# A change to a kernel

A Trainium2 kernel in Tile for eight cores. Each change is traced through the code before it is run; then its result is given, and at the end why.

## The inputs

From the reference program:

~~~python
D_MODEL = 1024
BATCH = 1
SEQ = 256
DEPTH = 2
N_MOD = 6
CONV_CH = 512
CONV_WIDTH = 31
N_HEADS = 8
HEAD_DIM = 64
ATTN_W = N_HEADS * HEAD_DIM
IDX_HEADS = 8
IDX_DIM = 32
TOPK_MAX = 256
Q_BLOCK = 128
ROPE_THETA = 10000.0
INDEX_SCALE = (IDX_DIM ** -0.5) * (IDX_HEADS ** -0.5)
N_BRANCH = 2
N_GROUPS = 4
EXPERTS_PER_GROUP = 8
N_EXPERTS = N_GROUPS * EXPERTS_PER_GROUP
TOP_K_INNER = 2
D_EXPERT = 256
EPS = 1e-6
IN_SIZES = (CONV_CH, CONV_CH, ATTN_W, HEAD_DIM, HEAD_DIM, IDX_HEADS * IDX_DIM, IDX_DIM, IDX_HEADS, N_BRANCH * D_MODEL)
N_IN = 2 * CONV_CH + ATTN_W + 2 * HEAD_DIM + IDX_HEADS * IDX_DIM + IDX_DIM + IDX_HEADS + N_BRANCH * D_MODEL
kernel_name = "hybrid_conformer_dsa_hmoe_adaln"
_drawn_inputs = setup_float32
def setup_float32(seed: int = 0) -> dict:
    key = jax.random.key(0)
    ks = jax.random.split(key, 32)
    f32 = jnp.float32
    def nrm(k, shape, scale):
        return jax.random.normal(k, shape, f32) * scale
    D = D_MODEL
    return {
        "x": nrm(ks[0], (BATCH, SEQ, D), 1.0),
        "c": nrm(ks[1], (BATCH, D), 1.0),
        "w_ada": nrm(ks[2], (DEPTH, D, N_MOD * D), 0.5 * D ** -0.5),
        "b_ada": nrm(ks[3], (DEPTH, N_MOD * D), 0.02),
        "g_norm1": 1.0 + nrm(ks[4], (DEPTH, D), 0.02),
        "w_in": nrm(ks[5], (DEPTH, D, N_IN), D ** -0.5),
        "q_norm_g": 1.0 + nrm(ks[6], (DEPTH, HEAD_DIM), 0.02),
        "k_norm_g": 1.0 + nrm(ks[7], (DEPTH, HEAD_DIM), 0.02),
        "conv_w": nrm(ks[8], (DEPTH, CONV_WIDTH, CONV_CH), CONV_WIDTH ** -0.5),
        "conv_b": nrm(ks[9], (DEPTH, CONV_CH), 0.02),
        "conv_ln_g": 1.0 + nrm(ks[10], (DEPTH, CONV_CH), 0.02),
        "conv_ln_b": nrm(ks[11], (DEPTH, CONV_CH), 0.02),
        "w_conv_out": nrm(ks[12], (DEPTH, CONV_CH, D), CONV_CH ** -0.5),
        "b_conv_out": nrm(ks[13], (DEPTH, D), 0.02),
        "w_attn_out": nrm(ks[14], (DEPTH, ATTN_W, D), ATTN_W ** -0.5),
        "w_out": nrm(ks[15], (DEPTH, D, D), D ** -0.5),
        "g_norm2": 1.0 + nrm(ks[16], (DEPTH, D), 0.02),
        "w_group": nrm(ks[17], (DEPTH, D, N_GROUPS), D ** -0.5),
        "b_group": nrm(ks[18], (DEPTH, N_GROUPS), 0.01),
        "w_router": nrm(ks[19], (DEPTH, D, N_EXPERTS), D ** -0.5),
        "b_router": nrm(ks[20], (DEPTH, N_EXPERTS), 0.01),
        "w_gate": nrm(ks[21], (DEPTH, N_EXPERTS, D, D_EXPERT), D ** -0.5),
        "w_up": nrm(ks[22], (DEPTH, N_EXPERTS, D, D_EXPERT), D ** -0.5),
        "w_down": nrm(ks[23], (DEPTH, N_EXPERTS, D_EXPERT, D), D_EXPERT ** -0.5),
    }
def setup_float32(seed=0):
    import zlib
    import numpy as np
    out = dict(_drawn_inputs(seed))
    spreads = {}
    factors = {'g_norm1': 5.105,
     'q_norm_g': 8.0,
     'k_norm_g': 8.0,
     'conv_b': 6.818,
     'conv_ln_g': 5.895,
     'conv_ln_b': 8.0,
     'b_conv_out': 8.0,
     'g_norm2': 3.167,
     'b_group': 8.0,
     'b_router': 6.659}
    for name, (base, spread) in spreads.items():
        noise = np.random.default_rng([zlib.crc32(name.encode()), seed]).standard_normal(out[name].shape)
        drawn = base * np.exp(spread * noise) if base else spread * noise
        out[name] = __import__('jax').numpy.asarray(drawn.astype(out[name].dtype))
    for name, factor in factors.items():
        out[name] = (out[name] * factor).astype(out[name].dtype)
    return out
def setup_inputs():
    return {k: jnp.asarray(v).astype(jnp.bfloat16) for k, v in setup_float32(0).items()}
~~~

## The kernel

This version passes the check below. Parts that the changes do not touch are left out, as marked.

~~~python
import numpy as np
import concourse.bass as bass
from concourse import mybir
F32 = mybir.dt.float32
BF = mybir.dt.bfloat16
F16 = mybir.dt.float16
AF = mybir.ActivationFunctionType
ALU = mybir.AluOpType
AX = mybir.AxisListType
G8 = [list(range(8))]
ALL = ("core_a", "core_b", "hbm")
BIG = 1e30
REPL = -3e38
EPS = 1e-6
def input_shard_spec():
    return {
        "x": (None, ALL, None),
        "w_ada": (None, None, ALL),
        "b_ada": (None, ALL),
        "conv_w": (None, None, ALL),
        "conv_b": (None, ALL),
        "w_conv_out": (None, None, ALL),
# ... lines 23 to 28 left out
def _tables():
    def rope(dim):
        inv = (np.float32(10000.0) ** (-np.arange(0, dim, 2, dtype=np.float32) / np.float32(dim))).astype(np.float32)
        ang = np.arange(256, dtype=np.float32)[:, None] * inv[None, :]
        c, s = np.cos(ang).astype(np.float32).T, np.sin(ang).astype(np.float32).T
        rep = 128 // dim
        return np.tile(np.concatenate([c, c], 0), (rep, 1)), np.tile(np.concatenate([s, s], 0), (rep, 1))
    def perm(dim):
        m = np.zeros((128, 128), np.float32)
        h = dim // 2
        for b in range(0, 128, dim):
            for i in range(h):
                m[b + i + h, b + i] = -1.0
                m[b + i, b + i + h] = 1.0
        return m
# ... lines 44 to 51 left out
    cf = np.concatenate([ident, blk, perm(64), perm(32), selj, mask2, mask4, c64, s64, c32, s32], 1)
# ... lines 53 to 62 left out
    cb = np.concatenate([idb, id2, rep, oh.reshape(128, 512)], 1)
    import ml_dtypes
    return cf.astype(np.float32), own.astype(np.float32), causal, cb.astype(ml_dtypes.bfloat16)
def kernel(tc, ins, outs):
    nc = tc.nc
    V, S, PE, GP, SP = nc.vector, nc.scalar, nc.tensor, nc.gpsimd, nc.sync
    cf_np, own_np, causal_np, cb_np = _tables()
    cf_d = nc.inline_tensor(cf_np, name="ctab_f")
    own_d = nc.inline_tensor(own_np, name="ctab_own")
    cau_d = nc.inline_tensor(causal_np, name="ctab_causal")
    cb_d = nc.inline_tensor(cb_np, name="ctab_b")
    pid = SP.partition_id()
    from contextlib import ExitStack
    with ExitStack() as es:
        cst = es.enter_context(tc.sbuf_pool(name="cst", bufs=1))
        wp = es.enter_context(tc.sbuf_pool(name="wp", bufs=2))
        wp1 = es.enter_context(tc.sbuf_pool(name="wp1", bufs=1))
# ... lines 80 to 83 left out
        class Act:
            keep = {"x", "qb", "kro", "vt", "tg", "mc", "maddb", "cau", "ho", "h2", "iqb", "ikoa", "kroa", "x1"}
            def tile(self, shape, dt, name=None, tag=None, bufs=None):
                n = int(np.prod(shape[1:])) * (4 if dt == F32 else 2)
                if tag is None or tag in self.keep or n < 128:
                    return pool_a.tile(shape, dt, name=name, tag=tag or name, bufs=bufs or 1)
                cls, nb = (("r1k", 14) if n <= 1024 else ("r2k", 5) if n <= 2048 else ("r4k", 1) if tag == "dg" else ("r8k", 4))
                return pool_a.tile(shape, dt, name=name, tag=cls, bufs=nb)
        pool_a = act
        act = Act()
        def pt(shape, dt=F32, name="pst"):
            return ps.tile(shape, dt, name=name, tag="ps")
        rows1 = cst.tile([52, 128], BF, name="rows1")
        SP.dma_start(out=rows1[0:8, :], in_=ins["c"][0, :].rearrange("(r p) -> r p", p=128))
        xrow = cst.tile([32, 1024], BF, name="xrow")
        SP.dma_start(out=xrow[:], in_=ins["x"][0, :, :])
        SP.dma_start(out=rows1[8:24, :], in_=ins["g_norm1"][:, :].rearrange("l (r p) -> (l r) p", p=128))
        SP.dma_start(out=rows1[24:40, :], in_=ins["g_norm2"][:, :].rearrange("l (r p) -> (l r) p", p=128))
        SP.dma_start(out=rows1[40:52, :], in_=ins["b_ada"][:, :].rearrange("l (r p) -> (l r) p", p=128))
        cb = cst.tile([128, cb_np.shape[1]], BF, name="cb")
        SP.dma_start(out=cb[:], in_=cb_d[:, :])
        identb = cb[:, 0:128]
        id2 = cb[:, 128:192]
        rep = cb[0:32, 192:320]
        oh = cb[0:4, 320:832].rearrange("p (e m) -> p e m", e=4)
        w_ada = {}
        def load_ada(l):
            t = wp1.tile([128, 8, 768], BF, name="w_ada", tag="w_ada")
            for hh in range(2):
                SP.dma_start(out=t[:, 4 * hh:4 * hh + 4, :], in_=ins["w_ada"][l, 512 * hh:512 * hh + 512, :].rearrange("(c p) n -> p c n", p=128))
            w_ada[l] = t
        load_ada(0)
        cf = cst.tile([128, cf_np.shape[1]], F32, name="cf")
        SP.dma_start(out=cf[:], in_=cf_d[:, :])
        ident, blk, perm64, perm32 = (cf[:, 128 * i:128 * i + 128] for i in range(4))
        selj, mask2, mask4 = cf[:, 512:544], cf[:, 544:546], cf[:, 546:550]
        c64, s64, c32, s32 = (cf[:, 550 + 256 * i:550 + 256 * i + 256] for i in range(4))
        own = cst.tile([128, 4, 32], F32, name="own")
        SP.dma_start(out=own[:], in_=own_d[bass.ds(pid, 1), :, :, :].rearrange("o p a t -> p (o a) t"))
        cau = cst.tile([32, 256], F32, name="cau")
        SP.dma_start(out=cau[:], in_=cau_d[bass.ds(pid, 1), :, :].rearrange("o q s -> (o q) s"))
        rows2 = cst.tile([98, 128], BF, name="rows2")
        for hh in range(2):
            cs = slice(64 * hh, 64 * hh + 64)
            SP.dma_start(out=rows2[0:16, cs], in_=ins["conv_ln_g"][:, :].rearrange("l (r p) -> (l r) p", p=64))
            SP.dma_start(out=rows2[16:32, cs], in_=ins["conv_ln_b"][:, :].rearrange("l (r p) -> (l r) p", p=64))
            SP.dma_start(out=rows2[32:94, cs], in_=ins["conv_w"][:, :, :].rearrange("l r p -> (l r) p"))
            SP.dma_start(out=rows2[94:96, cs], in_=ins["q_norm_g"][:, :])
            SP.dma_start(out=rows2[96:98, cs], in_=ins["k_norm_g"][:, :])
        brow = cst.tile([1, 2, 64 + 128 + 36], BF, name="brow")
        SP.dma_start(out=brow[:, :, 0:64], in_=ins["conv_b"][:, :].unsqueeze(0))
        SP.dma_start(out=brow[:, :, 64:192], in_=ins["b_conv_out"][:, :].unsqueeze(0))
        SP.dma_start(out=brow[:, :, 192:196], in_=ins["b_group"][:, :].unsqueeze(0))
        SP.dma_start(out=brow[:, :, 196:228], in_=ins["b_router"][:, :].unsqueeze(0))
        onesb = cst.tile([1, 256], BF, name="onesb")
        V.memset(onesb[:], 1.0)
        onesD = cst.tile([128, 128], F32, name="onesD")
        V.memset(onesD[:], 1.0 / 1024)
        onesC = cst.tile([64, 64], F32, name="onesC")
        V.memset(onesC[:], 1.0 / 512)
        epst = cst.tile([128, 1], F32, name="epst")
        V.memset(epst[:], EPS)
        W = {}
        def load_w(l):
            d = {}
            wi = ins["w_in"]
            def kc(ap):
                return ap.rearrange("(c p) n -> p c n", p=128)
            qkvi = wp1.tile([128, 8, 936], BF, name="w_qkvi", tag="w_qkvi")
            for hh in range(2):
                SP.dma_start(out=qkvi[:, 4 * hh:4 * hh + 4, :], in_=kc(wi[l, 512 * hh:512 * hh + 512, 1024:1960]))
            ab = wp.tile([128, 8, 2, 64], BF, name="w_ab", tag="w_ab")
            SP.dma_start(out=ab[:, :, 0, :], in_=kc(wi[l, :, bass.ds(pid * 64, 64)]))
            SP.dma_start(out=ab[:, :, 1, :], in_=kc(wi[l, :, bass.ds(pid * 64 + 512, 64)]))
            gt = wp.tile([128, 8, 2, 128], BF, name="w_gt", tag="w_gt")
            SP.dma_start(out=gt[:, :, 0, :], in_=kc(wi[l, :, bass.ds(pid * 128 + 1960, 128)]))
            SP.dma_start(out=gt[:, :, 1, :], in_=kc(wi[l, :, bass.ds(pid * 128 + 2984, 128)]))
            co = wp.tile([64, 8, 128], BF, name="w_co", tag="w_co")
            SP.dma_start(out=co[:], in_=ins["w_conv_out"][l, :, :].rearrange("(b p) n -> p b n", p=64))
            ao = wp.tile([64, 8, 128], BF, name="w_ao", tag="w_ao")
            SP.dma_start(out=ao[:], in_=ins["w_attn_out"][l, :, :].rearrange("(b p) n -> p b n", p=64))
            rt = wp.tile([128, 8, 36], BF, name="w_rt", tag="w_rt")
            SP.dma_start(out=rt[:, :, 0:4], in_=kc(ins["w_group"][l, :, :]))
            SP.dma_start(out=rt[:, :, 4:36], in_=kc(ins["w_router"][l, :, :]))
            wo = wp1.tile([128, 8, 1024], BF, name="w_o", tag="w_o")
            for hh in range(2):
                SP.dma_start(out=wo[:, 4 * hh:4 * hh + 4, :], in_=kc(ins["w_out"][l, 512 * hh:512 * hh + 512, :]))
            kk = wp1.tile([128, 8, 2, 64], BF, name="w_kk", tag="w_kk")
            GP.tensor_copy(out=kk[:], in_=qkvi[:, :, 512:576].unsqueeze(2).broadcast_to([128, 8, 2, 64]))
            ik = wp1.tile([128, 8, 4, 32], BF, name="w_ik", tag="w_ik")
            GP.tensor_copy(out=ik[:], in_=qkvi[:, :, 896:928].unsqueeze(2).broadcast_to([128, 8, 4, 32]))
            W[l] = dict(qkvi=qkvi, ab=ab, gt=gt, co=co, ao=ao, rt=rt, wo=wo, kk=kk, ik=ik)
        def load_e(l, e):
            g = moe.tile([128, 8, 256], BF, name="w_g", tag="w_g")
            SP.dma_start(out=g[:], in_=ins["w_gate"][l, e, :, :].rearrange("(c p) n -> p c n", p=128))
            u = moe.tile([128, 8, 256], BF, name="w_u", tag="w_u")
            SP.dma_start(out=u[:], in_=ins["w_up"][l, e, :, :].rearrange("(c p) n -> p c n", p=128))
            d = moe.tile([128, 2, 1024], BF, name="w_d", tag="w_d")
            SP.dma_start(out=d[:], in_=ins["w_down"][l, e, :, :].rearrange("(c p) n -> p c n", p=128))
            return g, u, d
        def xchg(out, in_, kind, pat):
            with tc.collective(replica_groups=G8, shared_outs=[out[:]], sems=1) as cc:
                (recv,) = cc.sems
                n = cc.remote_dma_broadcast_einops(out[:], in_[:], remote_sem=recv, **{kind: pat})
                cc.wait_inc(recv, n, acquire=[out[:]])
        def rsq(dst, src):
            y0 = act.tile(list(dst.shape), F32, name="rsy", tag="rsy")
            S.activation(y0[:], src[:], AF.Sqrt, bias=epst[:dst.shape[0]])
            V.reciprocal(out=dst[:], in_=y0[:])
        def split(hi, lo, src):
            V.tensor_copy(out=hi, in_=src)
            V.tensor_tensor(out=lo, in0=src, in1=hi, op=ALU.subtract)
        p1 = pt([128, 52])
        PE.matmul(p1[:], lhsT=rows1[:], rhs=identb[0:52, 0:52], start=True, stop=True)
        col1 = cst.tile([128, 52], F32, name="col1")
        V.tensor_copy(out=col1[:], in_=p1[:])
# ... lines 200 to 203 left out
        th = act.tile([128, 8], F32, name="c_th")
        S.activation(th[:], ccol, AF.Tanh, scale=0.5)
        sc = act.tile([128, 8], F32, name="c_s")
        V.scalar_tensor_tensor(out=sc[:], in0=th[:], scalar=1.0, in1=ccol, op0=ALU.add, op1=ALU.mult)
        sc2 = act.tile([128, 8], F32, name="c_s2")
        V.tensor_scalar(out=sc2[:], in0=sc[:], scalar1=0.5, scalar2=None, op0=ALU.mult)
        chl = cst.tile([128, 8, 2], F16, name="chl")
        split(chl[:, :, 0], chl[:, :, 1], sc2[:])
        moda = {}
        def ada(l):
            pm = pt([128, 6, 2])
            for m in range(6):
                for k in range(8):
                    PE.matmul(pm[:, m, :], lhsT=w_ada[l][:, k, 128 * m:128 * m + 128], rhs=chl[:, k, :], start=k == 0, stop=k == 7)
            mo = cst.tile([128, 6], F32, name=f"modo{l}")
            V.tensor_reduce(out=mo[:], in_=pm[:], axis=AX.X, op=ALU.add)
            mo2 = cst.tile([128, 6], F32, name=f"modp{l}")
            V.tensor_tensor(out=mo2[:], in0=mo[:], in1=bacol[l], op=ALU.add)
            ma = cst.tile([128, 8, 6], F32, name=f"moda{l}")
            xchg(ma, mo2, "repeat", "R p f -> S p R f")
            moda[l] = ma[:].rearrange("p r i -> p (r i)")
        ada(0)
        load_w(0)
        load_ada(1)
# ... lines 228 to 230 left out
        x = act.tile([128, 8, 32], F32, name="x", tag="x", bufs=2)
        V.tensor_copy(out=x[:], in_=px[:])
        p2 = pt([128, 98])
        PE.matmul(p2[:], lhsT=rows2[:], rhs=identb[0:98, 0:98], start=True, stop=True)
        col2 = cst.tile([128, 98], F32, name="col2")
        V.tensor_copy(out=col2[:], in_=p2[:])
        col2b = cst.tile([128, 62], BF, name="col2b")
        V.tensor_scalar(out=col2b[:], in0=p2[:, 32:94], scalar1=0.5, scalar2=None, op0=ALU.mult)
        lnh = cst.tile([64, 32], F32, name="lnh")
        V.tensor_scalar(out=lnh[:], in0=col2[0:64, 0:32], scalar1=0.5, scalar2=None, op0=ALU.mult)
        exq = {(0, e): load_e(0, e) for e in range(4)}
        def norm_h(x, gcol, l, jshift, jscale, nm):
            sq = act.tile([128, 8, 32], F32, name="sq", tag="sq")
            V.tensor_tensor(out=sq[:], in0=x[:], in1=x[:], op=ALU.mult)
            rd = act.tile([128, 32], F32, name="rd", tag="rd")
            V.tensor_reduce(out=rd[:], in_=sq[:].rearrange("p c t -> p t c"), axis=AX.X, op=ALU.add)
            pr = pt([128, 32])
            PE.matmul(pr[:], lhsT=onesD[:], rhs=rd[:], start=True, stop=True)
            rs = act.tile([128, 32], F32, name="rs", tag="rs")
            rsq(rs, pr)
            A = act.tile([128, 8], F32, name="A", tag="A")
            V.scalar_tensor_tensor(out=A[:], in0=moda[l][:, 8 * jscale:8 * jscale + 8], scalar=1.0, in1=gcol, op0=ALU.add, op1=ALU.mult)
            t1 = act.tile([128, 8, 32], F32, name="t1", tag="t1")
            V.tensor_tensor(out=t1[:], in0=x[:], in1=rs[:].unsqueeze(1).broadcast_to([128, 8, 32]), op=ALU.mult)
            t2 = act.tile([128, 8, 32], F32, name="t2", tag="t2")
            V.tensor_tensor(out=t2[:], in0=t1[:], in1=A[:].unsqueeze(2).broadcast_to([128, 8, 32]), op=ALU.mult)
            t3 = act.tile([128, 8, 32], F32, name="t3", tag="t3")
            V.tensor_tensor(out=t3[:], in0=t2[:], in1=moda[l][:, 8 * jshift:8 * jshift + 8].unsqueeze(2).broadcast_to([128, 8, 32]), op=ALU.add)
            ho = act.tile([128, 2, 8, 32], F16, name=nm, tag=nm)
            split(ho[:, 0, :, :], ho[:, 1, :, :].bitcast(BF), t3[:])
            return ho
        for l in range(2):
            w = W[l]
            ho = norm_h(x, g1col[l], l, 0, 1, "ho")
            ha = act.tile([128, 8, 2, 8, 32], F16, name="ha", tag="ha")
            xchg(ha, ho, "repeat", "R p h c t -> S p R h c t")
            def hloc(k, v):
                a = ho[:, v, k, :]
                return a if v == 0 else a.bitcast(BF)
            def hall(k, v):
                a = ha[:, :, v, k, :]
                return a if v == 0 else a.bitcast(BF)
            KV = [(k, v) for k in range(8) for v in range(2)]
# ... lines 274 to 277 left out
            q0 = act.tile([128, 4, 32], F32, name="q0", tag="q0")
            V.tensor_scalar(out=q0[:], in0=pq[:], scalar1=col2[:, 94 + l:95 + l], scalar2=None, op0=ALU.mult)
            qs = act.tile([128, 4, 32], F32, name="qs", tag="qs")
# ... lines 281 to 285 left out
            iq0 = act.tile([128, 2, 32], F32, name="iq0", tag="iq0")
            V.tensor_copy(out=iq0[:], in_=piq[:])
            hr4 = act.tile([128, 2, 8, 4, 32], F16, name="hr4", tag="hr4")
# ... lines 289 to 294 left out
            iw8 = act.tile([128, 2, 4], F32, name="iw8", tag="iw8")
            V.tensor_tensor(out=iw8[:], in0=piw[:].rearrange("p (t j) -> p t j", j=4), in1=mask4.unsqueeze(1).broadcast_to([128, 2, 4]), op=ALU.mult)
            iw = act.tile([128, 2], F32, name="iw", tag="iw")
            V.tensor_reduce(out=iw[:], in_=iw8[:], axis=AX.X, op=ALU.add)
            def rope(src, n, perm, cosb, sinb, nm):
                pr = pt([128, n])
                PE.matmul(pr[:], lhsT=perm, rhs=src, start=True, stop=True)
                a = act.tile([128, n], F32, name=nm + "a", tag=nm + "a")
                b = act.tile([128, n], F32, name=nm + "b", tag=nm + "b")
                V.tensor_tensor(out=a[:], in0=src, in1=cosb, op=ALU.mult)
                sh = [128, n // 32, 32] if len(cosb.shape) == 3 else [128, n]
                prv = pr[:].rearrange("p (a t) -> p a t", t=32) if len(sh) == 3 else pr[:]
                bv = b[:].rearrange("p (a t) -> p a t", t=32) if len(sh) == 3 else b[:]
                V.tensor_tensor(out=bv, in0=prv, in1=sinb, op=ALU.mult)
                V.tensor_tensor(out=a[:], in0=a[:], in1=b[:], op=ALU.add)
                return a
            def rope_own(src, m, perm, ci, nm):
                pr = pt([128, m, 32])
                PE.matmul(pr[:], lhsT=perm, rhs=src, start=True, stop=True)
                a = act.tile([128, m, 32], F32, name=nm + "a", tag=nm + "a")
                b = act.tile([128, m, 32], F32, name=nm + "b", tag=nm + "b")
                V.tensor_tensor(out=a[:], in0=src, in1=own[:, ci, :].unsqueeze(1).broadcast_to([128, m, 32]), op=ALU.mult)
                V.tensor_tensor(out=b[:], in0=pr[:], in1=own[:, ci + 1, :].unsqueeze(1).broadcast_to([128, m, 32]), op=ALU.mult)
                V.tensor_tensor(out=a[:], in0=a[:], in1=b[:], op=ALU.add)
                return a
            pqn = pt([128, 4, 32])
            PE.matmul(pqn[:], lhsT=blk, rhs=qs[:], start=True, stop=True)
            qr = act.tile([128, 4, 32], F32, name="qr", tag="qr")
# ... lines 323 to 325 left out
            qb = act.tile([128, 4, 2, 32], F32, name="qb", tag="qb")
# ... lines 327 to 329 left out
            iqb = act.tile([128, 2, 4, 32], F32, name="iqb", tag="iqb")
# ... lines 331 to 335 left out
            ik0 = act.tile([128, 256], F32, name="ik0", tag="ik0")
# ... lines 337 to 340 left out
            k0 = act.tile([128, 256], F32, name="k0", tag="k0")
            V.tensor_scalar(out=k0[:], in0=pk[:], scalar1=col2[:, 96 + l:97 + l], scalar2=None, op0=ALU.mult)
            ks = act.tile([128, 256], F32, name="ks", tag="ks")
            S.activation(ks[:], pk[:], AF.Square)
            iko = rope(ik0[:], 256, perm32, c32, s32, "iko")
            rel = act.tile([128, 2, 256], F32, name="rel", tag="rel")
# ... lines 347 to 353 left out
            wk = act.tile([32, 256], F32, name="wk", tag="wk")
            V.tensor_tensor(out=wk[:], in0=psc[:], in1=cau[:], op=ALU.add)
            for it in range(8):
                m8 = act.tile([32, 8], F32, name="m8", tag="m8", bufs=2)
                V.max(out=m8[:], in_=wk[:])
                V.match_replace(out=wk[:], in_to_replace=m8[:], in_values=wk[:], imm_value=REPL)
            madd = act.tile([32, 256], F32, name="madd", tag="madd")
            V.tensor_scalar(out=madd[:], in0=wk[:], scalar1=REPL, scalar2=-BIG, op0=ALU.not_equal, op1=ALU.mult)
            maddb = act.tile([32, 256], BF, name="maddb", tag="maddb")
# ... lines 363 to 365 left out
            kr = act.tile([128, 256], F32, name="kr", tag="kr")
# ... lines 367 to 372 left out
            vT = act.tile([64, 256], F32, name="vT", tag="vT")
# ... lines 374 to 377 left out
            vt = act.tile([128, 2, 64], F32, name="vt", tag="vt")
# ... lines 379 to 382 left out
            tb = act.tile([64, 256], F32, name="tb", tag="tb")
            S.activation(tb[:], pab[64:128, :], AF.Tanh, scale=0.5)
            glu = act.tile([64, 256], F32, name="glu", tag="glu")
            V.scalar_tensor_tensor(out=glu[:], in0=tb[:], scalar=1.0, in1=pab[0:64, :], op0=ALU.add, op1=ALU.mult)
            gh = act.tile([128, 286], F16, name="gh", tag="gh")
# ... lines 388 to 390 left out
            dg = act.tile([128, 31, 64], BF, name="dg", tag="dg")
# ... lines 392 to 397 left out
            cy = act.tile([64, 256], F32, name="cy", tag="cy")
            S.copy(cy[:], pc[:])
            ca = act.tile([64, 8, 32], F32, name="ca", tag="ca")
            xchg(ca, cy, "rearrange", "R p (S t) -> S p R t")
            cr = act.tile([64, 32], F32, name="cr", tag="cr")
# ... lines 403 to 405 left out
            xc = act.tile([64, 8, 32], F32, name="xc", tag="xc")
            V.tensor_tensor(out=xc[:], in0=ca[:], in1=pmu[:].unsqueeze(1).broadcast_to([64, 8, 32]), op=ALU.subtract)
            xq = act.tile([64, 8, 32], F32, name="xq", tag="xq")
            V.tensor_tensor(out=xq[:], in0=xc[:], in1=xc[:], op=ALU.mult)
            cr2 = act.tile([64, 32], F32, name="cr2", tag="cr2")
# ... lines 411 to 413 left out
            crs = act.tile([64, 32], F32, name="crs", tag="crs")
# ... lines 415 to 419 left out
            cz = act.tile([64, 8, 32], F32, name="cz", tag="cz")
            V.scalar_tensor_tensor(out=cz[:], in0=xq[:], scalar=1.0, in1=xc[:], op0=ALU.add, op1=ALU.mult)
            czh = act.tile([64, 2, 8, 32], F16, name="czh", tag="czh")
            split(czh[:, 0], czh[:, 1].bitcast(BF), cz[:])
            cza = act.tile([64, 8, 2, 8, 32], F16, name="cza", tag="cza")
            xchg(cza, czh, "repeat", "R p h b t -> S p R h b t")
# ... lines 426 to 429 left out
            tg = act.tile([128, 2, 256], F32, name="tg", tag="tg")
# ... lines 431 to 437 left out
            mc = act.tile([128, 256], F32, name="mc", tag="mc")
            V.scalar_tensor_tensor(out=mc[:], in0=tg[:, 0, :], scalar=1.0, in1=pyc[:], op0=ALU.add, op1=ALU.mult)
            P = act.tile([128, 2, 256], F32, name="P", tag="P")
            sm = act.tile([128, 2], F32, name="sm", tag="sm")
            dgi = act.tile([128, 2, 128], F32, name="dgi", tag="dgi")
            for t in range(2):
# ... lines 444 to 446 left out
                mx = act.tile([128, 1], F32, name="mx", tag="mx", bufs=2)
                V.tensor_reduce(out=mx[:], in_=pS[:], axis=AX.X, op=ALU.max)
                nmx = act.tile([128, 1], F32, name="nmx", tag="nmx", bufs=2)
                V.tensor_scalar(out=nmx[:], in0=mx[:], scalar1=-0.125, scalar2=None, op0=ALU.mult)
                S.activation(P[:, t, :], pS[:], AF.Exp, bias=nmx[:], scale=0.125, accum_out=sm[:, t:t + 1])
                ri = act.tile([128, 1], F32, name="ri", tag="ri", bufs=2)
                V.reciprocal(out=ri[:], in_=sm[:, t:t + 1])
                V.tensor_scalar(out=dgi[:, t, :], in0=ident, scalar1=ri[:], scalar2=None, op0=ALU.mult)
            pT = act.tile([128, 2, 256], F32, name="pT", tag="pT")
# ... lines 456 to 466 left out
            oh_ = act.tile([64, 2, 8, 32], F16, name="oh_", tag="oh_")
            split(oh_[:, 0].rearrange("p h q -> p (h q)"), oh_[:, 1].bitcast(BF).rearrange("p h q -> p (h q)"), po[:])
            oa = act.tile([64, 8, 2, 8, 32], F16, name="oa", tag="oa")
# ... lines 470 to 475 left out
            ma = act.tile([128, 256], F32, name="ma", tag="ma")
            V.scalar_tensor_tensor(out=ma[:], in0=tg[:, 1, :], scalar=1.0, in1=pya[:], op0=ALU.add, op1=ALU.mult)
            V.tensor_tensor(out=ma[:], in0=ma[:], in1=mc[:], op=ALU.add)
            mh = act.tile([128, 8, 2, 32], F16, name="mh", tag="mh")
            mav = ma[:].rearrange("p (s t) -> p s t", t=32)
            split(mh[:, :, 0, :], mh[:, :, 1, :].bitcast(BF), mav)
            mo = act.tile([128, 8, 2, 32], F16, name="mo", tag="mo")
# ... lines 483 to 488 left out
            hg = act.tile([128, 8], F32, name="hg", tag="hg")
            V.tensor_scalar(out=hg[:], in0=moda[l][:, 16:24], scalar1=0.5, scalar2=None, op0=ALU.mult)
            dx = act.tile([128, 8, 32], F32, name="dx", tag="dx")
            V.tensor_tensor(out=dx[:], in0=pw[:], in1=hg[:].unsqueeze(2).broadcast_to([128, 8, 32]), op=ALU.mult)
            x1 = act.tile([128, 8, 32], F32, name="x1", tag="x", bufs=2)
            V.tensor_tensor(out=x1[:], in0=x[:], in1=dx[:], op=ALU.add)
            if l == 0:
                ada(1)
                load_w(1)
            h2 = norm_h(x1, g2col[l], l, 3, 4, "h2")
            NV = 2 if l == 0 else 1
            h2a = act.tile([128, 8, NV, 8, 32], F16, name="h2a", tag="ha")
            h2s = h2[:] if NV == 2 else h2[:, 0:1]
            with tc.collective(replica_groups=G8, shared_outs=[h2a[:]], sems=1) as cc:
                (recv,) = cc.sems
                n = cc.remote_dma_broadcast_einops(h2a[:], h2s, remote_sem=recv, repeat="R p h c t -> S p R h c t")
                cc.wait_inc(recv, n, acquire=[h2a[:]])
# ... lines 506 to 510 left out
            lg = act.tile([32, 36], F32, name="lg", tag="lg")
            V.tensor_copy(out=lg[:], in_=pr[:])
            gm = act.tile([32, 1], F32, name="gm", tag="gm")
            V.tensor_reduce(out=gm[:], in_=lg[:, 0:4], axis=AX.X, op=ALU.max)
            ngm = act.tile([32, 1], F32, name="ngm", tag="ngm")
            V.tensor_scalar(out=ngm[:], in0=gm[:], scalar1=-1.0, scalar2=None, op0=ALU.mult)
            ge = act.tile([32, 4], F32, name="ge", tag="ge")
            gs = act.tile([32, 1], F32, name="gs", tag="gs")
            S.activation(ge[:], lg[:, 0:4], AF.Exp, bias=ngm[:], accum_out=gs[:])
            goh = act.tile([32, 4], F32, name="goh", tag="goh")
            V.tensor_scalar(out=goh[:], in0=lg[:, 0:4], scalar1=gm[:], scalar2=None, op0=ALU.is_equal)
            em = act.tile([32, 4, 8], F32, name="em", tag="em")
            V.tensor_tensor(out=em[:], in0=lg[:, 4:36].rearrange("p (g e) -> p g e", e=8), in1=goh[:].unsqueeze(2).broadcast_to([32, 4, 8]), op=ALU.mult)
            ei = act.tile([32, 8], F32, name="ei", tag="ei")
            V.tensor_reduce(out=ei[:], in_=em[:].rearrange("p g e -> p e g"), axis=AX.X, op=ALU.add)
            t8 = act.tile([32, 8], F32, name="t8", tag="t8")
            V.max(out=t8[:], in_=ei[:])
            nt = act.tile([32, 1], F32, name="nt", tag="nt")
            V.tensor_scalar(out=nt[:], in0=t8[:, 0:1], scalar1=-1.0, scalar2=None, op0=ALU.mult)
            ee = act.tile([32, 8], F32, name="ee", tag="ee")
            S.activation(ee[:], ei[:], AF.Exp, bias=nt[:])
            e2 = act.tile([32, 8], F32, name="e2", tag="e2")
            es_ = act.tile([32, 1], F32, name="es_", tag="es_")
            V.scalar_tensor_tensor(out=e2[:], in0=ei[:], scalar=t8[:, 1:2], in1=ee[:], op0=ALU.is_ge, op1=ALU.mult, accum_out=es_[:])
            den = act.tile([32, 1], F32, name="den", tag="den")
            V.tensor_tensor(out=den[:], in0=es_[:], in1=gs[:], op=ALU.mult)
            rden = act.tile([32, 1], F32, name="rden", tag="rden")
            V.reciprocal(out=rden[:], in_=den[:])
            V.tensor_scalar(out=e2[:], in0=e2[:], scalar1=rden[:], scalar2=None, op0=ALU.mult)
            cm = act.tile([32, 4, 8], F32, name="cm", tag="cm")
# ... lines 541 to 543 left out
            cmT = act.tile([32, 2, 32], F16, name="cmT", tag="cmT")
            split(cmT[:, 0, :], cmT[:, 1, :], pct[:])
            cma = act.tile([4, 8, 2, 32], F16, name="cma", tag="cma")
            xchg(cma, cmT, "rearrange", "R (S e) v t -> S e R v t")
            yp = [psy.tile([128, 2, 256], F32, name=f"yp{i}", tag=f"yp{i}") for i in range(4)]
            for e in range(4):
# ... lines 550 to 552 left out
                for pdst, wt in ((pgt, wg), (put, wu)):
                    for m in range(2):
                        KN = [(k, v) for k in range(8) for v in range(NV)]
# ... lines 556 to 558 left out
                tgt = act.tile([128, 2, 256], F32, name="tgt", tag="tgt", bufs=2)
                S.activation(tgt[:], pgt[:], AF.Tanh, scale=0.5)
                sg = act.tile([128, 2, 256], F32, name="sg", tag="sg", bufs=2)
# ... lines 562 to 565 left out
                cbs = act.tile([128, 256], F32, name="cbs", tag="cbs", bufs=2)
                S.activation(cbs[:], pcb[:], AF.Copy, scale=0.5)
                V.tensor_tensor(out=sg[:], in0=sg[:], in1=put[:], op=ALU.mult)
                hd = act.tile([128, 2, 256], F32, name="hd", tag="hd", bufs=2)
                GP.tensor_tensor(out=hd[:], in0=sg[:], in1=cbs[:].unsqueeze(1).broadcast_to([128, 2, 256]), op=ALU.mult)
                hh = act.tile([128, 2, 256], F16, name="hh", tag="hh", bufs=2)
                V.tensor_copy(out=hh[:], in_=hd[:])
                if NV == 2:
                    hlw = act.tile([128, 2, 256], BF, name="hlw", tag="hlw", bufs=2)
# ... lines 575 to 581 left out
                if l == 0:
                    exq[(1, e)] = load_e(1, e)
            PDT = F32 if l == 0 else BF
            yo = act.tile([128, 8, 8, 32], PDT, name="yo", tag="yo")
# ... lines 586 to 592 left out
            yi = act.tile([128, 8, 8, 32], PDT, name="yi", tag="yi")
            xchg(yi, yo, "rearrange", "R p S c t -> S p R c t")
            ys = act.tile([128, 256], F32, name="ys", tag="ys")
# ... lines 596 to 598 left out
            x = act.tile([128, 8, 32], F32, name="x2", tag="x", bufs=2)
            V.tensor_tensor(out=x[:].rearrange("p c t -> p (c t)"), in0=x1[:].rearrange("p c t -> p (c t)"), in1=ys[:], op=ALU.add)
        xo = act.tile([32, 1024], BF, name="xo")
# ... lines 602 to 606 left out
        xa = wp1.tile([32, 8, 1024], BF, name="xa", tag="w_o")
        xchg(xa, xo, "repeat", "R p f -> S p R f")
        SP.dma_start(out=outs[0][0, :, :].rearrange("(r p) f -> p r f", p=32), in_=xa[:])
~~~

## The check

Each version is built for the chip and then run in the instruction-level simulator with its race detector on. The run must end, and the outputs must be finite and agree with the reference within bounds. A version can fail by a data race, a semaphore race, a deadlock, NaN or inf, wrong values, a read of memory that it has not written, or a refusal by the build. The simulator fills memory that was never written with NaN and refuses most reads of bytes that still belong to an earlier tile. Tile gives a tile its slot at its first write; tiles of one tag take their slots in the order in which the code first writes them, while other ready work may be reordered; a deadlock over slots is found when the kernel is built.

## Change 1, to the kernel above

~~~diff
--- before.py
+++ after.py
@@ -93,15 +93,18 @@
         act = Act()
         def pt(shape, dt=F32, name="pst"):
             return ps.tile(shape, dt, name=name, tag="ps")
+        after = [None]
+        def ld(out, in_):
+            d = SP.dma_start(out=out, in_=in_)
+            if after[0] is not None:
+                tc.add_manual_dep(d.ins, after[0].ins.name, mybir.DependencyInfo(mybir.DependencyClass.Sync, mybir.DependencyReason.DATA), reason="load window")
+            return d
         rows1 = cst.tile([52, 128], BF, name="rows1")
         SP.dma_start(out=rows1[0:8, :], in_=ins["c"][0, :].rearrange("(r p) -> r p", p=128))
         xrow = cst.tile([32, 1024], BF, name="xrow")
         SP.dma_start(out=xrow[:], in_=ins["x"][0, :, :])
-        SP.dma_start(out=rows1[8:24, :], in_=ins["g_norm1"][:, :].rearrange("l (r p) -> (l r) p", p=128))
-        SP.dma_start(out=rows1[24:40, :], in_=ins["g_norm2"][:, :].rearrange("l (r p) -> (l r) p", p=128))
-        SP.dma_start(out=rows1[40:52, :], in_=ins["b_ada"][:, :].rearrange("l (r p) -> (l r) p", p=128))
         cb = cst.tile([128, cb_np.shape[1]], BF, name="cb")
-        SP.dma_start(out=cb[:], in_=cb_d[:, :])
+        SP.dma_start(out=cb[:, 0:128], in_=cb_d[:, 0:128])
         identb = cb[:, 0:128]
         id2 = cb[:, 128:192]
         rep = cb[0:32, 192:320]
@@ -109,32 +112,20 @@
         w_ada = {}
         def load_ada(l):
             t = wp1.tile([128, 8, 768], BF, name="w_ada", tag="w_ada")
-            for hh in range(2):
-                SP.dma_start(out=t[:, 4 * hh:4 * hh + 4, :], in_=ins["w_ada"][l, 512 * hh:512 * hh + 512, :].rearrange("(c p) n -> p c n", p=128))
+            for hh in range(4):
+                ld(t[:, 2 * hh:2 * hh + 2, :], ins["w_ada"][l, 256 * hh:256 * hh + 256, :].rearrange("(c p) n -> p c n", p=128))
             w_ada[l] = t
         load_ada(0)
+        SP.dma_start(out=rows1[8:24, :], in_=ins["g_norm1"][:, :].rearrange("l (r p) -> (l r) p", p=128))
+        SP.dma_start(out=rows1[24:40, :], in_=ins["g_norm2"][:, :].rearrange("l (r p) -> (l r) p", p=128))
+        SP.dma_start(out=rows1[40:52, :], in_=ins["b_ada"][:, :].rearrange("l (r p) -> (l r) p", p=128))
         cf = cst.tile([128, cf_np.shape[1]], F32, name="cf")
-        SP.dma_start(out=cf[:], in_=cf_d[:, :])
+        SP.dma_start(out=cf[:, 0:550], in_=cf_d[:, 0:550])
         ident, blk, perm64, perm32 = (cf[:, 128 * i:128 * i + 128] for i in range(4))
         selj, mask2, mask4 = cf[:, 512:544], cf[:, 544:546], cf[:, 546:550]
         c64, s64, c32, s32 = (cf[:, 550 + 256 * i:550 + 256 * i + 256] for i in range(4))
         own = cst.tile([128, 4, 32], F32, name="own")
         SP.dma_start(out=own[:], in_=own_d[bass.ds(pid, 1), :, :, :].rearrange("o p a t -> p (o a) t"))
-        cau = cst.tile([32, 256], F32, name="cau")
-        SP.dma_start(out=cau[:], in_=cau_d[bass.ds(pid, 1), :, :].rearrange("o q s -> (o q) s"))
-        rows2 = cst.tile([98, 128], BF, name="rows2")
-        for hh in range(2):
-            cs = slice(64 * hh, 64 * hh + 64)
-            SP.dma_start(out=rows2[0:16, cs], in_=ins["conv_ln_g"][:, :].rearrange("l (r p) -> (l r) p", p=64))
-            SP.dma_start(out=rows2[16:32, cs], in_=ins["conv_ln_b"][:, :].rearrange("l (r p) -> (l r) p", p=64))
-            SP.dma_start(out=rows2[32:94, cs], in_=ins["conv_w"][:, :, :].rearrange("l r p -> (l r) p"))
-            SP.dma_start(out=rows2[94:96, cs], in_=ins["q_norm_g"][:, :])
-            SP.dma_start(out=rows2[96:98, cs], in_=ins["k_norm_g"][:, :])
-        brow = cst.tile([1, 2, 64 + 128 + 36], BF, name="brow")
-        SP.dma_start(out=brow[:, :, 0:64], in_=ins["conv_b"][:, :].unsqueeze(0))
-        SP.dma_start(out=brow[:, :, 64:192], in_=ins["b_conv_out"][:, :].unsqueeze(0))
-        SP.dma_start(out=brow[:, :, 192:196], in_=ins["b_group"][:, :].unsqueeze(0))
-        SP.dma_start(out=brow[:, :, 196:228], in_=ins["b_router"][:, :].unsqueeze(0))
         onesb = cst.tile([1, 256], BF, name="onesb")
         V.memset(onesb[:], 1.0)
         onesD = cst.tile([128, 128], F32, name="onesD")
@@ -144,48 +135,51 @@
         epst = cst.tile([128, 1], F32, name="epst")
         V.memset(epst[:], EPS)
         W = {}
-        def load_w(l):
-            d = {}
-            wi = ins["w_in"]
-            def kc(ap):
-                return ap.rearrange("(c p) n -> p c n", p=128)
+        wi = ins["w_in"]
+        def kc(ap):
+            return ap.rearrange("(c p) n -> p c n", p=128)
+        def load_w1(l):
             qkvi = wp1.tile([128, 8, 936], BF, name="w_qkvi", tag="w_qkvi")
-            for hh in range(2):
-                SP.dma_start(out=qkvi[:, 4 * hh:4 * hh + 4, :], in_=kc(wi[l, 512 * hh:512 * hh + 512, 1024:1960]))
-            ab = wp.tile([128, 8, 2, 64], BF, name="w_ab", tag="w_ab")
-            SP.dma_start(out=ab[:, :, 0, :], in_=kc(wi[l, :, bass.ds(pid * 64, 64)]))
-            SP.dma_start(out=ab[:, :, 1, :], in_=kc(wi[l, :, bass.ds(pid * 64 + 512, 64)]))
-            gt = wp.tile([128, 8, 2, 128], BF, name="w_gt", tag="w_gt")
-            SP.dma_start(out=gt[:, :, 0, :], in_=kc(wi[l, :, bass.ds(pid * 128 + 1960, 128)]))
-            SP.dma_start(out=gt[:, :, 1, :], in_=kc(wi[l, :, bass.ds(pid * 128 + 2984, 128)]))
-            co = wp.tile([64, 8, 128], BF, name="w_co", tag="w_co")
-            SP.dma_start(out=co[:], in_=ins["w_conv_out"][l, :, :].rearrange("(b p) n -> p b n", p=64))
-            ao = wp.tile([64, 8, 128], BF, name="w_ao", tag="w_ao")
-            SP.dma_start(out=ao[:], in_=ins["w_attn_out"][l, :, :].rearrange("(b p) n -> p b n", p=64))
-            rt = wp.tile([128, 8, 36], BF, name="w_rt", tag="w_rt")
-            SP.dma_start(out=rt[:, :, 0:4], in_=kc(ins["w_group"][l, :, :]))
-            SP.dma_start(out=rt[:, :, 4:36], in_=kc(ins["w_router"][l, :, :]))
-            wo = wp1.tile([128, 8, 1024], BF, name="w_o", tag="w_o")
-            for hh in range(2):
-                SP.dma_start(out=wo[:, 4 * hh:4 * hh + 4, :], in_=kc(ins["w_out"][l, 512 * hh:512 * hh + 512, :]))
+            for hh in range(4):
+                ld(qkvi[:, 2 * hh:2 * hh + 2, :], kc(wi[l, 256 * hh:256 * hh + 256, 1024:1960]))
             kk = wp1.tile([128, 8, 2, 64], BF, name="w_kk", tag="w_kk")
             GP.tensor_copy(out=kk[:], in_=qkvi[:, :, 512:576].unsqueeze(2).broadcast_to([128, 8, 2, 64]))
             ik = wp1.tile([128, 8, 4, 32], BF, name="w_ik", tag="w_ik")
             GP.tensor_copy(out=ik[:], in_=qkvi[:, :, 896:928].unsqueeze(2).broadcast_to([128, 8, 4, 32]))
-            W[l] = dict(qkvi=qkvi, ab=ab, gt=gt, co=co, ao=ao, rt=rt, wo=wo, kk=kk, ik=ik)
+            W[l] = dict(qkvi=qkvi, kk=kk, ik=ik)
+        def load_w2(l):
+            ab = wp.tile([128, 8, 2, 64], BF, name="w_ab", tag="w_ab")
+            ld(ab[:, :, 0, :], kc(wi[l, :, bass.ds(pid * 64, 64)]))
+            ld(ab[:, :, 1, :], kc(wi[l, :, bass.ds(pid * 64 + 512, 64)]))
+            gt = wp.tile([128, 8, 2, 128], BF, name="w_gt", tag="w_gt")
+            ld(gt[:, :, 0, :], kc(wi[l, :, bass.ds(pid * 128 + 1960, 128)]))
+            ld(gt[:, :, 1, :], kc(wi[l, :, bass.ds(pid * 128 + 2984, 128)]))
+            co = wp.tile([64, 8, 128], BF, name="w_co", tag="w_co")
+            ld(co[:], ins["w_conv_out"][l, :, :].rearrange("(b p) n -> p b n", p=64))
+            ao = wp.tile([64, 8, 128], BF, name="w_ao", tag="w_ao")
+            ld(ao[:], ins["w_attn_out"][l, :, :].rearrange("(b p) n -> p b n", p=64))
+            rt = wp.tile([128, 8, 36], BF, name="w_rt", tag="w_rt")
+            ld(rt[:, :, 0:4], kc(ins["w_group"][l, :, :]))
+            ld(rt[:, :, 4:36], kc(ins["w_router"][l, :, :]))
+            W[l].update(ab=ab, gt=gt, co=co, ao=ao, rt=rt)
+        def load_w3(l):
+            wo = wp1.tile([128, 8, 1024], BF, name="w_o", tag="w_o")
+            for hh in range(4):
+                ld(wo[:, 2 * hh:2 * hh + 2, :], kc(ins["w_out"][l, 256 * hh:256 * hh + 256, :]))
+            W[l].update(wo=wo)
         def load_e(l, e):
             g = moe.tile([128, 8, 256], BF, name="w_g", tag="w_g")
-            SP.dma_start(out=g[:], in_=ins["w_gate"][l, e, :, :].rearrange("(c p) n -> p c n", p=128))
+            ld(g[:], ins["w_gate"][l, e, :, :].rearrange("(c p) n -> p c n", p=128))
             u = moe.tile([128, 8, 256], BF, name="w_u", tag="w_u")
-            SP.dma_start(out=u[:], in_=ins["w_up"][l, e, :, :].rearrange("(c p) n -> p c n", p=128))
+            ld(u[:], ins["w_up"][l, e, :, :].rearrange("(c p) n -> p c n", p=128))
             d = moe.tile([128, 2, 1024], BF, name="w_d", tag="w_d")
-            SP.dma_start(out=d[:], in_=ins["w_down"][l, e, :, :].rearrange("(c p) n -> p c n", p=128))
+            ld(d[:], ins["w_down"][l, e, :, :].rearrange("(c p) n -> p c n", p=128))
             return g, u, d
         def xchg(out, in_, kind, pat):
             with tc.collective(replica_groups=G8, shared_outs=[out[:]], sems=1) as cc:
                 (recv,) = cc.sems
                 n = cc.remote_dma_broadcast_einops(out[:], in_[:], remote_sem=recv, **{kind: pat})
-                cc.wait_inc(recv, n, acquire=[out[:]])
+                return cc.wait_inc(recv, n, acquire=[out[:]])
         def rsq(dst, src):
             y0 = act.tile(list(dst.shape), F32, name="rsy", tag="rsy")
             S.activation(y0[:], src[:], AF.Sqrt, bias=epst[:dst.shape[0]])
@@ -211,34 +205,26 @@
         split(chl[:, :, 0], chl[:, :, 1], sc2[:])
         moda = {}
         def ada(l):
-            pm = pt([128, 6, 2])
-            for m in range(6):
-                for k in range(8):
-                    PE.matmul(pm[:, m, :], lhsT=w_ada[l][:, k, 128 * m:128 * m + 128], rhs=chl[:, k, :], start=k == 0, stop=k == 7)
+            pm = pt([128, 6, 4, 2])
+            for hf in range(4):
+                for m in range(6):
+                    for k in range(2):
+                        PE.matmul(pm[:, m, hf, :], lhsT=w_ada[l][:, 2 * hf + k, 128 * m:128 * m + 128], rhs=chl[:, 2 * hf + k, :], start=k == 0, stop=k == 1)
             mo = cst.tile([128, 6], F32, name=f"modo{l}")
-            V.tensor_reduce(out=mo[:], in_=pm[:], axis=AX.X, op=ALU.add)
+            V.tensor_reduce(out=mo[:], in_=pm[:].rearrange("p m a b -> p m (a b)"), axis=AX.X, op=ALU.add)
             mo2 = cst.tile([128, 6], F32, name=f"modp{l}")
             V.tensor_tensor(out=mo2[:], in0=mo[:], in1=bacol[l], op=ALU.add)
             ma = cst.tile([128, 8, 6], F32, name=f"moda{l}")
             xchg(ma, mo2, "repeat", "R p f -> S p R f")
             moda[l] = ma[:].rearrange("p r i -> p (r i)")
+        load_w1(0)
         ada(0)
-        load_w(0)
-        load_ada(1)
         px = pt([128, 8, 32])
         for c in range(8):
             PE.matmul(px[:, c, :], lhsT=xrow[:, 128 * c:128 * c + 128], rhs=identb[0:32, 0:32], start=True, stop=True)
         x = act.tile([128, 8, 32], F32, name="x", tag="x", bufs=2)
         V.tensor_copy(out=x[:], in_=px[:])
-        p2 = pt([128, 98])
-        PE.matmul(p2[:], lhsT=rows2[:], rhs=identb[0:98, 0:98], start=True, stop=True)
-        col2 = cst.tile([128, 98], F32, name="col2")
-        V.tensor_copy(out=col2[:], in_=p2[:])
-        col2b = cst.tile([128, 62], BF, name="col2b")
-        V.tensor_scalar(out=col2b[:], in0=p2[:, 32:94], scalar1=0.5, scalar2=None, op0=ALU.mult)
-        lnh = cst.tile([64, 32], F32, name="lnh")
-        V.tensor_scalar(out=lnh[:], in0=col2[0:64, 0:32], scalar1=0.5, scalar2=None, op0=ALU.mult)
-        exq = {(0, e): load_e(0, e) for e in range(4)}
+        exq = {}
         def norm_h(x, gcol, l, jshift, jscale, nm):
             sq = act.tile([128, 8, 32], F32, name="sq", tag="sq")
             V.tensor_tensor(out=sq[:], in0=x[:], in1=x[:], op=ALU.mult)
@@ -262,15 +248,46 @@
         for l in range(2):
             w = W[l]
             ho = norm_h(x, g1col[l], l, 0, 1, "ho")
-            ha = act.tile([128, 8, 2, 8, 32], F16, name="ha", tag="ha")
-            xchg(ha, ho, "repeat", "R p h c t -> S p R h c t")
+            hah = act.tile([128, 8, 8, 32], F16, name="hah", tag="hah")
+            hal = act.tile([128, 8, 8, 32], F16, name="hal", tag="hal")
+            with tc.collective(replica_groups=G8, shared_outs=[hah[:], hal[:]], sems=2) as cc:
+                n = cc.remote_dma_broadcast_einops(hah[:], ho[:, 0], remote_sem=cc.sems[0], repeat="R p c t -> S p R c t")
+                n = cc.remote_dma_broadcast_einops(hal[:], ho[:, 1], remote_sem=cc.sems[1], repeat="R p c t -> S p R c t")
+                cc.wait_inc(cc.sems[0], n, acquire=[hah[:]])
+                wha = cc.wait_inc(cc.sems[1], n, acquire=[hal[:]])
+            if l == 0:
+                after[0] = wha
+                ld(cf[:, 550:], cf_d[:, 550:])
+                cau = cst.tile([32, 256], F32, name="cau")
+                ld(cau[:], cau_d[bass.ds(pid, 1), :, :].rearrange("o q s -> (o q) s"))
+                rows2 = cst.tile([98, 128], BF, name="rows2")
+                for hh in range(2):
+                    cs = slice(64 * hh, 64 * hh + 64)
+                    ld(rows2[0:16, cs], ins["conv_ln_g"][:, :].rearrange("l (r p) -> (l r) p", p=64))
+                    ld(rows2[16:32, cs], ins["conv_ln_b"][:, :].rearrange("l (r p) -> (l r) p", p=64))
+                    ld(rows2[32:94, cs], ins["conv_w"][:, :, :].rearrange("l r p -> (l r) p"))
+                    ld(rows2[94:96, cs], ins["q_norm_g"][:, :])
+                    ld(rows2[96:98, cs], ins["k_norm_g"][:, :])
+                brow = cst.tile([1, 2, 64 + 128 + 36], BF, name="brow")
+                ld(brow[:, :, 0:64], ins["conv_b"][:, :].unsqueeze(0))
+                ld(brow[:, :, 64:192], ins["b_conv_out"][:, :].unsqueeze(0))
+                ld(brow[:, :, 192:196], ins["b_group"][:, :].unsqueeze(0))
+                ld(brow[:, :, 196:228], ins["b_router"][:, :].unsqueeze(0))
+                load_w2(0)
+                p2 = pt([128, 98])
+                PE.matmul(p2[:], lhsT=rows2[:], rhs=identb[0:98, 0:98], start=True, stop=True)
+                col2 = cst.tile([128, 98], F32, name="col2")
+                V.tensor_copy(out=col2[:], in_=p2[:])
+                col2b = cst.tile([128, 62], BF, name="col2b")
+                V.tensor_scalar(out=col2b[:], in0=p2[:, 32:94], scalar1=0.5, scalar2=None, op0=ALU.mult)
+                lnh = cst.tile([64, 32], F32, name="lnh")
+                V.tensor_scalar(out=lnh[:], in0=col2[0:64, 0:32], scalar1=0.5, scalar2=None, op0=ALU.mult)
             def hloc(k, v):
                 a = ho[:, v, k, :]
                 return a if v == 0 else a.bitcast(BF)
             def hall(k, v):
-                a = ha[:, :, v, k, :]
-                return a if v == 0 else a.bitcast(BF)
-            KV = [(k, v) for k in range(8) for v in range(2)]
+                return hah[:, :, k, :] if v == 0 else hal[:, :, k, :].bitcast(BF)
+            KV = [(k, v) for v in range(2) for k in range(8)]
             pq = pt([128, 4, 32])
             for m in range(4):
                 for k, v in KV:
@@ -398,7 +415,10 @@
             cy = act.tile([64, 256], F32, name="cy", tag="cy")
             S.copy(cy[:], pc[:])
             ca = act.tile([64, 8, 32], F32, name="ca", tag="ca")
-            xchg(ca, cy, "rearrange", "R p (S t) -> S p R t")
+            wca = xchg(ca, cy, "rearrange", "R p (S t) -> S p R t")
+            if l == 0:
+                after[0] = wca
+                load_w3(0)
             cr = act.tile([64, 32], F32, name="cr", tag="cr")
             V.tensor_reduce(out=cr[:], in_=ca[:].rearrange("p r t -> p t r"), axis=AX.X, op=ALU.add)
             pmu = pt([64, 32])
@@ -422,7 +442,12 @@
             czh = act.tile([64, 2, 8, 32], F16, name="czh", tag="czh")
             split(czh[:, 0], czh[:, 1].bitcast(BF), cz[:])
             cza = act.tile([64, 8, 2, 8, 32], F16, name="cza", tag="cza")
-            xchg(cza, czh, "repeat", "R p h b t -> S p R h b t")
+            wcz = xchg(cza, czh, "repeat", "R p h b t -> S p R h b t")
+            after[0] = wcz
+            if l == 0:
+                exq[(0, 0)] = load_e(0, 0)
+            else:
+                exq[(1, 3)] = load_e(1, 3)
             pg = pt([128, 2, 256])
             for g in range(2):
                 for k, v in KV:
@@ -492,9 +517,6 @@
             V.tensor_tensor(out=dx[:], in0=pw[:], in1=hg[:].unsqueeze(2).broadcast_to([128, 8, 32]), op=ALU.mult)
             x1 = act.tile([128, 8, 32], F32, name="x1", tag="x", bufs=2)
             V.tensor_tensor(out=x1[:], in0=x[:], in1=dx[:], op=ALU.add)
-            if l == 0:
-                ada(1)
-                load_w(1)
             h2 = norm_h(x1, g2col[l], l, 3, 4, "h2")
             NV = 2 if l == 0 else 1
             h2a = act.tile([128, 8, NV, 8, 32], F16, name="h2a", tag="ha")
@@ -502,7 +524,15 @@
             with tc.collective(replica_groups=G8, shared_outs=[h2a[:]], sems=1) as cc:
                 (recv,) = cc.sems
                 n = cc.remote_dma_broadcast_einops(h2a[:], h2s, remote_sem=recv, repeat="R p h c t -> S p R h c t")
-                cc.wait_inc(recv, n, acquire=[h2a[:]])
+                wh2 = cc.wait_inc(recv, n, acquire=[h2a[:]])
+            if l == 0:
+                after[0] = wh2
+                for e in range(1, 4):
+                    exq[(0, e)] = load_e(0, e)
+                load_ada(1)
+                load_w1(1)
+                load_w2(1)
+                load_w3(1)
             pr = pt([32, 36])
             for k, v in KV:
                 lh = h2[:, v, k, :]
@@ -579,8 +609,10 @@
                         for v in range(NV):
                             PE.matmul(dst, lhsT=wd[:, k, 128 * c:128 * c + 128], rhs=(hh if v == 0 else hlw)[:, k, :],
                                       start=(e == 0 and c % 2 == 0 and k == 0 and v == 0), stop=(e == 3 and k == 1 and v == NV - 1), skip_group_check=True)
-                if l == 0:
+                if l == 0 and e < 3:
                     exq[(1, e)] = load_e(1, e)
+                if l == 0 and e == 1:
+                    ada(1)
             PDT = F32 if l == 0 else BF
             yo = act.tile([128, 8, 8, 32], PDT, name="yo", tag="yo")
             for i in range(4):
~~~

### Trace

1. Hunks in diff order.
 - Adds `after`, `ld` (a load plus a manual edge). The `cb` load becomes `cb[:, 0:128]`; three `rows1` loads move below `load_ada(0)`.
 - `load_ada` goes from 2 to 4 pieces. The `cf` load becomes columns 0:550. `cau`, `rows2` and `brow` are removed here.
 - `load_w` is split into `load_w1/2/3`; `load_e` uses `ld`; `xchg` returns its wait.
 - `ada`: `pm` becomes [128,6,4,2], one `ps` tile. `load_w1(0)` goes before `ada(0)`. The `p2` block and the expert preload leave.
 - `ha` becomes `hah` and `hal`, with two semaphores. In layer 0 come `cf[:, 550:]`, `cau`, `rows2`, `brow`, `load_w2(0)` and the `p2` block. `KV` order changes.
 - `load_w3(0)` follows the `ca` exchange; `load_e(0,0)` or `load_e(1,3)` follows `cza`.
 - After `h2a` come experts 1 to 3 and the layer 1 loads. `ada(1)` moves to `e == 1`; in-loop `load_e(1, e)` is limited to `e < 3`.

2. `rows1`. Rows 0:8 are loaded first, 8:24, 24:40 and 40:52 after `load_ada(0)`. The reader `PE.matmul(p1[:], lhsT=rows1[:], ...)` stands later. All 52 rows are covered, and Tile orders reader after writers. The reader's other operand `identb[0:52, 0:52]` lies in `cb` columns 0:128, still loaded. This closes.

3. `w_ada` pieces. hh = 0 writes chunks 0:2 from rows 0:256; hh = 3 writes chunks 6:8 from rows 768:1024. All eight chunks are covered. `qkvi` and `wo` use the same split over the same 1024 rows. Closed by the index ranges.

4. `ada` accumulation. `pm` holds 48 fp32 columns, 192 bytes, one bank. Group (m=0, hf=0) multiplies chunks 0 and 1, starting at k = 0 and stopping at k = 1; then m = 1, up to m = 5, then hf = 1, and finally hf = 3 with chunks 6 and 7. Does each new start damage earlier groups? The Trainium skill page on PSUM states that a first matmul clears written bits over the whole bank and not data, and harms only a group still open. Each group here finishes before the next begins. The reduction over `(a b)`, 8 contiguous values, adds four partial sums times hi and lo, which is the former total. It closes.

5. `hah` and `hal`. Each is 8·8·32·2 = 4096 bytes, so each falls in `r8k` with 4 slots, where `ha` took one slot. Could the slots lock? Printed order: `hah`, `hal`, `hr4` (4096), `cza` (8192), `oa` (8192), `h2a`, `yo`, `yi`. The first four fill the slots; `oa` is fifth and takes what `hr4`, an early index operand, leaves. `h2a` can follow the last use of `hah` in the gates. No tile in that list needs a later one to be released. Slot size stays 8192. Closed as far as the printed tiles go.

6. The two-semaphore exchange. The high and low halves go out by the same `repeat` broadcast, each into an SBUF tile, so the overwritten `n` is the same count. Each wait acquires its own destination. `hall` returns `hah[:, :, k, :]` or the bitcast `hal`, both [128, 8, 32]. `KV` still starts at (0,0) and ends at (7,1), with every pair once. Order of a finite sum changes only.

7. Manual edges. `ld` names the exchange wait last stored in `after[0]`, if there is one. At `after[0] = wha` the loads follow a wait that needs only `ho`. `load_w3(0)` waits on `ca`, which uses `cy`, not `wo`. `load_e(0,0)` waits on `cza`, before any expert use. Experts 1 to 3 wait on the `h2a` exchange, which needs `x1` and moda[0] and none of those experts' weights. No edge points at something that needs its own load. The argument order of `add_manual_dep` is builder behaviour; the verdict does not rest on it.

8. Weight names. `w = W[l]` keeps the dictionary, and `W[l].update(...)` mutates it, so `w` later sees `ab`, `gt`, `co`, `ao`, `rt`, `wo`. `W[1]` is made in layer 0 before the l = 1 lookup. `moda[1]` is made at e = 1, before `norm_h` of layer 1. Experts: (0,0), (0,1..3), (1,0..2), (1,3), all eight loaded once and in the earlier order. These close.

9. `cf`, `cau`, `rows2`, `brow`. `cf[:, 0:550]` covers ident, blk, perm64, perm32, selj and masks; `cf[:, 550:]` covers the four rope tables, each 256 wide, before the rope calls. `rows2` has the same five pieces for both column halves, ahead of `p2`. `brow` has all four parts. All of these were removed and put back.

10. `cb`. Which writer covers its remaining columns? `cb_np` is `concatenate([idb, id2, rep, oh.reshape(128, 512)], 1)`, and the slices give 128 + 64 + 128 + 512 = 832 columns. The old line `SP.dma_start(out=cb[:], in_=cb_d[:, :])` wrote all of them. The new line is `SP.dma_start(out=cb[:, 0:128], in_=cb_d[:, 0:128])`. For `cf` the second part returns as `ld(cf[:, 550:], cf_d[:, 550:])`. For `cb` no such line exists in any added hunk: after `wha` the list is `cf`, `cau`, `rows2`, `brow`, `load_w2(0)`.

11. So columns 128:832 have no writer, while `id2 = cb[:, 128:192]`, `rep = cb[0:32, 192:320]` and `oh = cb[0:4, 320:832]` still name them. The lines that read the three names are among those left out. The printed shapes fit them: `dg` is [128, 31, 64] BF next to a 64-wide `id2`; `maddb` is a [32, 256] BF operand for the 32-row `rep`; `cma` has 4 partitions and four experts, matching `oh` for `pcb`. The unchanged body keeps those reads, and in the passing version they had data. `cst` has one buffer and `cb` its own space, so no earlier tile supplies bytes. A read there meets memory that was never written, which is filled with NaN, in layer 0 on every schedule.

12. Weighing. Steps 2 to 9 close on printed lines. Step 11 depends on no timing and comes long before the output: the first use of `rep` or `id2` in layer 0 reads unwritten bytes. The root event is the unwritten read. The forecast is a failure by that read, with NaN as the alternative label.

Verdict before the run: it reads memory that it has not written, or goes out of bounds (chance of passing: 3 in 100).

### Result

The version read memory that it had not written, or went out of bounds.

~~~text
concourse.bass_interp.WorkerFailure: Worker process crashed during simulation: 1 (exit code 1), 2 (exit code 1), 3 (exit code 1), 4 (exit code 1), 5 (exit code 1), 6 (exit code 1), 7 (exit code 1), 8 (exit code 1)
Worker 1 raised RuntimeError: Attempt to read data for sbuf tensor cb_121 (id: 8) accessed memory that's uninitialized
(The other workers' errors are in this exception's `raised`, and on stderr.)
~~~

## Trying a fix

Steps 10 and 11 found it: the tensor `cb_121` of the message is `cb`, whose load was cut to columns 0:128, so 128:832 have no writer. The repair supplies those 704 columns where `cf` gets its second part, keeping the short first load.

~~~diff
--- before.py
+++ after.py
@@ -258,4 +258,5 @@
             if l == 0:
                 after[0] = wha
+                ld(cb[:, 128:], cb_d[:, 128:])
                 ld(cf[:, 550:], cf_d[:, 550:])
                 cau = cst.tile([32, 256], F32, name="cau")
~~~

The added load covers columns 128:832 of `cb` before the layer 0 body that reads `id2`, `rep` and `oh`; columns 0:128 keep their own load, so all 832 are written. No tile and no space is added, and its edge names the same wait as the `cf` load. What remains is a fault that the worker crash hid, in the two-semaphore exchange, the `r8k` slots or the delayed weight loads. The build already got past slot allocation, which makes this the smaller weight. Chance of passing: 88 in 100.

The patched version passed the check.

The run confirms that the second `cb` load closes the unwritten read, and the check found no other fault behind it; the patched version was not run on a chip. The patch cures the fault: the missing columns now get the table's data, and the short first load stays. It gives up none of the change. An `SP.dma_start` of the same columns right after `load_ada(0)` would also do. That the layer 0 body reads the three slices is inferred, since the lines that read them are left out.

## Why change 1 failed

The rule is in the check and the message: the simulator refuses most reads of bytes that no instruction has written. Before the change one line, `SP.dma_start(out=cb[:], in_=cb_d[:, :])`, filled the whole table and so protected every slice of it.

A chip would be harmed (not run): nothing in the program puts the constants there, so the lines that read those columns would use whatever SBUF held.

The trace in hindsight. The forecast was right. Steps 10 and 11 decided it and hold. Step 11 inferred the readers of `id2`, `rep` and `oh` from printed shapes, since those lines are left out; the message settles that some unwritten part of `cb` is read. Step 12 names the first use of `rep` or `id2`; which of the three names is read first remains open, as the message gives no column. Step 5 closed the `r8k` slots only for printed tiles, and step 7 left the argument order of `add_manual_dep` open; the patched version keeps both and passed, so the check accepts them. Step 7 also speaks of loads that wait on an exchange; `cc.wait_inc` as written here only declares a count, which by itself holds later accesses to the acquired buffers, so whether the manual edge delays the loads is not shown, and the verdict does not rest on it. The run of the patched version showed no second fault.

To carry over. When a change narrows one load of a constant table to its first columns, add up the table's width and find, for each table separately, the load that writes the further columns that are still read; a tail load for one table does not cover its neighbour.
